# A change to a kernel

A Trainium2 kernel in Tile for eight cores. Each change is traced through the code before it is run; then its result is given, and at the end why.

## The inputs

From the reference program:

~~~python
D_MODEL = 1024
BATCH = 1
SEQ = 256
DEPTH = 1
DEC_BATCH = 1
DEC_SEQ = 2048
PAST_LEN = 128
GLA_HEADS = 4
GLA_WIDTH = D_MODEL // 2
GLA_DV = GLA_WIDTH // GLA_HEADS
GLA_DK = GLA_DV // 2
GLA_KWIDTH = GLA_HEADS * GLA_DK
GLA_GATE_RANK = 16
GLA_GATE_TAU = 16.0
GLA_CHUNK = 64
SGU_HEADS = 4
SGU_WIDTH = D_MODEL // 4
SGU_HEAD_DIM = SGU_WIDTH // SGU_HEADS
SGU_CHUNK = 128
POOL_WINDOWS = (2, 4, 8, 16)
POOL_GROUPS = len(POOL_WINDOWS)
POOL_WIDTH = D_MODEL // 4
POOL_GROUP_DIM = POOL_WIDTH // POOL_GROUPS
MIX_WIDTH = GLA_WIDTH + SGU_WIDTH + POOL_WIDTH
D_FF = ((8 * D_MODEL // 3 + 127) // 128) * 128
EPS = 1e-6
IN_PARTS = (GLA_KWIDTH, GLA_KWIDTH, GLA_WIDTH, GLA_WIDTH, 2 * GLA_GATE_RANK,
            SGU_WIDTH, SGU_WIDTH, POOL_WIDTH)
IN_WIDTH = sum(IN_PARTS)
IN_SPLITS = tuple(int(s) for s in np.cumsum(IN_PARTS)[:-1])
kernel_name = "hybrid_gla_sgu_pool_encoder"
_first_inputs = setup_float32
_narrow_inputs = setup_float32
~~~

The reference program's inputs, by name, type and shape, before any split over the cores:

~~~text
x_prompt: bfloat16 [1, 256, 1024]
x_sample: bfloat16 [1, 2048, 1024]
norm1_g: bfloat16 [1, 1024]
w_in: bfloat16 [1, 1024, 2336]
gla_gate_w2: bfloat16 [1, 2, 16, 256]
gla_gate_b: bfloat16 [1, 2, 256]
gla_norm_g: bfloat16 [1, 512]
sgu_ln_g: bfloat16 [1, 256]
sgu_ln_b: bfloat16 [1, 256]
sgu_w: bfloat16 [1, 4, 128, 128]
sgu_b: bfloat16 [1, 4, 128]
pool_w: bfloat16 [1, 4, 64, 64]
pool_scale: bfloat16 [1, 256]
w_o: bfloat16 [1, 1024, 1024]
norm2_g: bfloat16 [1, 1024]
w_ffn_in: bfloat16 [1, 1024, 5632]
conv_w: bfloat16 [1, 3, 2816]
conv_b: bfloat16 [1, 2816]
w_ffn_out: bfloat16 [1, 2816, 1024]
norm_f: bfloat16 [1024]
~~~

## The kernel

This version passes the check below. Parts that the changes do not touch are left out, as marked.

~~~python
import numpy as np
import ml_dtypes
import concourse.bass as bass
from concourse import libnrt, mybir
from concourse.kernels.custom_comms.mesh import (
    tile_mesh_allgather_device,
    tile_mesh_alltoall_device,
)
RG = [list(range(8))]
BF = mybir.dt.bfloat16
F32 = mybir.dt.float32
AF = mybir.ActivationFunctionType
OP = mybir.AluOpType
EPS = 1e-6
NT = 290
SB_ROW = 110
def input_shard_spec():
    return {}
def _consts():
    j = np.arange(128)[:, None]
    i = np.arange(128)[None, :]
    f = np.float32
# ... lines 23 to 48 left out
def _table():
    t = np.zeros((8, 128, 36), np.float32)
    for r in range(8):
        t[r, :, 0:8] = r > 0
        t[r, :, 8:16] = r < 7
        t[r, :, 16:24] = r > 0
        t[r, :, 24:32] = r < 7
        t[r, :, 32:36] = [r > 0, r < 7, r > 0, r < 7]
    return t
BW = 288 + 136 + 136
# ... lines 59 to 62 left out
            def m(src, t0, n, size):
                tt = t0 + np.arange(n)[None, :]
                ss = np.asarray(src)[:, None]
                lo, hi = np.maximum(tt - h, 0), np.minimum(tt + h, size)
                return ((ss >= lo) & (ss < hi)) / (hi - lo) - (ss == tt)
# ... lines 68 to 77 left out
def kernel(tc, ins, outs):
    nc = tc.nc
    V, S, G, T = nc.vector, nc.scalar, nc.gpsimd, nc.tensor
    x_p, x_s = ins["x_prompt"][0], ins["x_sample"][0]
    carr, coff = _consts()
    cdram = nc.inline_tensor(carr, name="ctab")
    tdram = nc.inline_tensor(_table(), name="rtab")
    bdram = nc.inline_tensor(_bands(), name="btab")
    PE, ACT, DVE = mybir.EngineType.PE, mybir.EngineType.Activation, mybir.EngineType.DVE
    from contextlib import ExitStack
    with ExitStack() as es:
# ... lines 89 to 91 left out
        def ps(shape, dt=F32, name="ps"):
            return pp.tile(shape, dt, tag="ps", name=name)
# ... lines 94 to 96 left out
        xs = cp.tile([128, 2, 1024], BF, name="xs")
        xm = cp.tile([128, 1024], BF, name="xm")
        xh = mp.tile([32, 1024], BF, name="xh")
        xc = mp.tile([128, 1024], BF, name="xc")
        cb = cp.tile([128, carr.shape[1]], BF, name="cb")
        tab = cp.tile([128, 36], F32, name="tab")
        bands = mp.tile([128, 4, BW], BF, name="bands")
        wz = cp.tile([128, 512], BF, name="wz")
        stg1 = mp.tile([128, 128], BF, name="stg1")
        stg = mp.tile([128, 128], BF, name="stg")
        eps = cp.tile([128, 1], F32, name="eps")
        w2a = mp.tile([33, 512], BF, name="w2a")
        lrT = mp.tile([33, 384], BF, name="lrT")
        hT = mp.tile([128, 8, 512], BF, name="hT")
        KD = mp.tile([128, 2, 2, 384], BF, name="KD")
        QP = mp.tile([128, 3, 2, 2, 2, 128], BF, name="QP")
        Vt = mp.tile([128, 3, 512], BF, name="Vt")
        SS = mp.tile([128, 8, 128], BF, name="SS")
# ... lines 115 to 118 left out
        V.memset(eps[:], EPS)
        V.memset(lrT[0:32, :], 0.0)
        V.memset(lrT[32:33, :], 1.0)
        V.memset(stg[:], 0.0)
        V.memset(xm[32:64, :], 0.0)
        V.memset(xm[64:128, :], 0.0)
        V.memset(KD[:, :, :, 288:384], 0.0)
        V.memset(hT[:, :, 320:384], 0.0)
        V.memset(SS[:, 0, 0:64], 0.0)
        V.memset(SS[:, 7, 64:128], 0.0)
        S.dma_start(out=stg1[0:8, :], in_=ins["norm1_g"][0].rearrange("(a b) -> a b", b=128))
        r_sp = nc.sync.partition_id()
        nc.sync.dma_start(out=xm[0:32, :], in_=x_p[bass.ds(r_sp * 32, 32), :])
        for t in range(2):
            nc.sync.dma_start(
                out=xs[:, t, :], in_=x_s[bass.ds(r_sp * 256 + t * 128, 128), :]
            )
        nc.sync.dma_start(out=cb[:], in_=cdram[:, :])
        r_g = nc.gpsimd.partition_id()
        r_v = nc.vector.partition_id()
        G.dma_start(out=xh[0:8, :], in_=x_s[bass.ds((r_g * 256 + 2040) % 2048, 8), :])
        G.dma_start(out=xh[8:16, :], in_=x_s[bass.ds((r_g * 256 + 256) % 2048, 8), :])
        G.dma_start(out=xh[16:24, :], in_=x_p[bass.ds((r_g * 32 + 248) % 256, 8), :])
        G.dma_start(out=xh[24:32, :], in_=x_p[bass.ds((r_g * 32 + 32) % 256, 8), :])
        G.memset(QP[:].rearrange("p a b c d e -> p (a b c d e)"), 0.0)
        G.memset(Vt[32:64, 2, :], 0.0)
        G.memset(Vt[64:128, 2, :], 0.0)
# ... lines 146 to 150 left out
        def wpiece(name):
            return wp.tile([128, 2048], BF, tag="w", name=name)
        def wload_cols(src, c0, name, gate=None):
            t = wpiece(name)
            v = t[:].rearrange("p (k n) -> p k n", k=8)
            d = nc.sync.dma_start(out=v, in_=src[:, :, c0 : c0 + 256])
            if gate is not None:
                after(d, gate)
            if src is w_1:
                n = len(ffn_loads)
                after(d, 1 if n < 11 else 2)
                ffn_loads.append(d)
            return v
        def wload_rows(src, k0, name, gate=None):
            t = wpiece(name)
            v = t[:].rearrange("p (k n) -> p k n", k=2)
            d = nc.sync.dma_start(out=v, in_=src[:, k0 : k0 + 2, :])
            if gate is not None:
                after(d, gate)
            return v
        wlr = mp.tile([128, 8, 32], BF, name="wlr")
        nc.sync.dma_start(out=wlr[:], in_=w_in[:, :, 1536:1568])
        for d in range(2):
            nc.sync.dma_start(
                out=w2a[16 * d : 16 * d + 16, 256 * d : 256 * d + 256],
                in_=ins["gla_gate_w2"][0, d],
            )
        nc.sync.dma_start(
            out=w2a[32:33, :],
            in_=ins["gla_gate_b"][:, :, :].rearrange("a d k -> a (d k)"),
        )
        nc.sync.dma_start(out=xc[:], in_=x_p[bass.ds((r_sp // 4) * 128, 128), :])
        wk = wload_cols(w_in, 256, "wk")
        wv = [wload_cols(w_in, 512, "wv0"), wload_cols(w_in, 768, "wv1")]
        wq = wload_cols(w_in, 0, "wq")
        wg = [wload_cols(w_in, 1024, "wg0"), wload_cols(w_in, 1280, "wg1")]
        wsr = mp.tile([128, 4, 128], BF, name="wsr")
        nc.sync.dma_start(out=wsr[:], in_=ins["sgu_w"][0].rearrange("h t s -> t h s"))
        wvs = wload_cols(w_in, 1824, "wvs")
        wxp = wload_cols(w_in, 2080, "wxp")
        wu = wload_cols(w_in, 1568, "wu")
        lnp = mp.tile([128, 2, 256], BF, name="lnp")
        pwr = mp.tile([128, 2, 64], BF, name="pwr")
        for src, out in ((ins["sgu_ln_g"], 0), (ins["sgu_ln_b"], 1)):
            nc.sync.dma_start(out=lnp[:, out, :], in_=src[:, :].partition_broadcast(128).rearrange("p a n -> p (a n)"))
        nc.sync.dma_start(out=pwr[:], in_=ins["pool_w"][0].rearrange("(q g) c d -> (g c) q d", g=2))
        nc.sync.dma_start(out=tab[:], in_=tdram[bass.ds(r_sp, 1), :, :].rearrange("a p n -> p (a n)"))
        nc.sync.dma_start(out=bands[:], in_=bdram[bass.ds(r_sp, 1), :, :].rearrange("a p (w n) -> p (a w) n", w=4))
        wo = [None] * 4
        def after(d, g):
            tc.add_manual_dep(
                d.ins,
                gates_[g].ins.name,
                mybir.DependencyInfo(mybir.DependencyClass.Sync, mybir.DependencyReason.DATA),
                reason="keep the queue free for the exchanges",
            )
        rows = {}
        n = 0
        for nm, src, cnt in (
            ("gng", ins["gla_norm_g"][0], 4),
            ("psc", ins["pool_scale"][0], 2),
            ("g2", ins["norm2_g"][0], 8),
            ("cbias", ins["conv_b"][0], 22),
            ("gf", ins["norm_f"][:], 8),
        ):
            G.dma_start(out=stg[n : n + cnt, :], in_=src.rearrange("(a b) -> a b", b=128))
            rows[nm] = n
            n += cnt
        G.dma_start(
            out=stg[n : n + 66, :],
            in_=ins["conv_w"][0].rearrange("t (a b) -> (t a) b", b=128),
        )
        rows["cw"] = n
        n += 66
        assert n == SB_ROW
        G.dma_start(out=stg[n : n + 4, :], in_=ins["sgu_b"][0])
        pwb = mp.tile([128, 2, 128], BF, name="pwb")
        G.memset(pwb[:], 0.0)
        MIX = cp.tile([128, 8, NT], BF, name="MIX")
        G.memset(MIX[:, :, 256:258], 0.0)
        def C(k):
            a, b = coff[k]
            return cb[:, a:b]
        ident, ones = C("id"), C("one")
        mo = tc.manual_schedule(engines={PE, ACT, DVE})
        mo.__enter__()
        def warm(n, cols=512):
            p = ps([128, 512])
            for _ in range(n):
                T.matmul(p[:, 0:cols], wz[:, 0:128], wz[:, 0:cols], start=True, stop=True)
        ss1 = cp.tile([128, 5], F32, name="ss1")
        rs1 = cp.tile([128, 5], F32, name="rs1")
        xn = mp.tile([128, 5, 1024], BF, name="xn")
        srcs = [xs[:, 0, :], xs[:, 1, :], xm[:], xc[:], xh[:]]
        def rstd(out, in_, tmp):
            S.activation(tmp, in_, AF.Ln, bias=eps[0 : in_.shape[0]])
            S.activation(out, tmp, AF.Exp, scale=-0.5)
        def norm1_sq(t, act=True):
            junk = sp.tile([128, 1024], BF, tag="junk", name="junk")
            s = srcs[t]
            n = s.shape[0]
            if act:
                S.activation(junk[0:n], s, AF.Square, scale=1.0 / 32, accum_out=ss1[0:n, t : t + 1])
            else:
                V.tensor_tensor_reduce(junk[0:n], s, s, 1.0 / 1024, 0.0, OP.mult, OP.add, ss1[0:n, t : t + 1])
        def norm1_rs(t):
            n = srcs[t].shape[0]
            lt = sp.tile([128, 1], F32, tag="lt", bufs=5, name="lt")
            rstd(rs1[0:n, t : t + 1], ss1[0:n, t : t + 1], lt[0:n])
        def norm1_xn(t):
            n = srcs[t].shape[0]
            V.tensor_scalar(xn[0:n, t, :], srcs[t], rs1[0:n, t : t + 1], None, OP.mult)
        warm(4)
        norm1_sq(2)
        norm1_sq(0)
        norm1_rs(0)
        norm1_rs(2)
        norm1_sq(1, False)
        norm1_xn(0)
        norm1_rs(1)
        norm1_xn(1)
        norm1_xn(2)
        warm(9)
        pst1 = ps([128, 128], BF)
        T.transpose(pst1[:], stg1[:], ident)
        vec1 = cp.tile([128, 8], F32, name="vec1")
        warm(2)
        pt4 = [ps([128, 2, 2, 128], BF) for _ in range(4)]
        ptm = ps([128, 8, 128], BF)
        def xT(t):
            for k in range(8):
                T.transpose(pt4[k // 2][:, k % 2, t, :], xn[:, t, 128 * k : 128 * k + 128], ident)
        xT(0)
        xT(1)
        for k in range(8):
            T.transpose(ptm[:, k, :], xn[:, 2, 128 * k : 128 * k + 128], ident)
        warm(3)
        V.tensor_copy(vec1[:], pst1[:, 0:8])
        def hev(k, act):
            src = pt4[k // 2][:, k % 2].rearrange("p a b -> p (a b)")
            if act:
                S.activation(hT[:, k, 0:256], src, AF.Copy, scale=vec1[:, k : k + 1])
            else:
                V.tensor_scalar(hT[:, k, 0:256], src, vec1[:, k : k + 1], None, OP.mult)
        for k in (4, 5, 6, 7):
            hev(k, True)
        for k in (0, 1, 2, 3):
            hev(k, False)
        V.tensor_tensor(
            hT[:, :, 256:288],
            ptm[:, :, 0:32],
            vec1[:].unsqueeze(2).to_broadcast([128, 8, 32]),
            OP.mult,
        )
        p = ps([32, 288])
        for i, k in enumerate((0, 4, 1, 5, 2, 6, 3, 7)):
            T.matmul(p[:], wlr[:, k, :], hT[:, k, 0:288], start=i == 0, stop=i == 7)
        kT = mp.tile([128, 2, 288], BF, name="kT")
        qT = mp.tile([128, 2, 288], BF, name="qT")
        def featmm(w, c0, n0=0, n1=288):
            p = ps([128, n1 - n0])
            for k in range(8):
                T.matmul(p[:], w[:, k, c0 : c0 + 128], hT[:, k, n0:n1], start=k == 0, stop=k == 7)
            return p
        norm1_sq(3, False)
        S.copy(lrT[0:32, 0:288], p[:])
        norm1_rs(3)
        norm1_xn(3)
        LA = mp.tile([128, 3, 512], BF, name="LA")
        pk0 = ps([128, 288])
        for k in range(4):
            T.matmul(pk0[:], wk[:, k, 0:128], hT[:, k, 0:288], start=k == 0, stop=False)
        zz, na = [], []
        for c in range(3):
            z = ps([128, 512])
            T.matmul(z[:], lrT[:, 128 * c : 128 * c + 128], w2a[:], start=True, stop=True)
            zz.append(z)
            na.append(sp.tile([128, 512], F32, tag="na", bufs=3, name="na"))
        for c in range(2):
            S.activation(na[c][:], zz[c][:], AF.Abs)
        V.tensor_scalar(na[2][:], zz[2][:], 0.0, None, OP.max)
        V.scalar_tensor_tensor(na[2][:], na[2][:], 2.0, zz[2][:], OP.mult, OP.subtract)
        def ze(c):
            S.activation(na[c][:], na[c][:], AF.Exp, scale=-1.0)
        def zl(c):
            S.activation(na[c][:], na[c][:], AF.Ln, bias=1.0)
        def zo(c):
            V.scalar_tensor_tensor(LA[:, c, :], zz[c][:], 0.0, na[c][:], OP.min, OP.subtract)
        for k in range(4, 8):
            T.matmul(pk0[:], wk[:, k, 0:128], hT[:, k, 0:288], start=False, stop=k == 7)
        ze(0)
        ze(1)
# ... lines 343 to 350 left out
        def vmm(c):
            n = 128 if c < 2 else 32
            p = ps([n, 512])
            for k in range(8):
                for hf in range(2):
                    T.matmul(
                        p[:, 256 * hf : 256 * hf + 256],
                        hT[:, k, 128 * c : 128 * c + n],
                        wv[hf][:, k, :],
                        start=(k == 0 and hf == 0),
# ... lines 361 to 364 left out
        def vev(c, p):
            n = 128 if c < 2 else 32
            S.copy(Vt[0:n, c, :], p[:])
        pv0 = vmm(0)
        zo(1)
        zo(2)
        E1 = mp.tile([128, 3, 2, 2, 128], BF, name="E1")
        E2 = mp.tile([128, 3, 2, 2, 128], BF, name="E2")
        XE = mp.tile([128, 3, 2, 2, 4], F32, name="XE")
        px = ps([128, 3, 4, 4])
        g4s = []
        for c in range(3):
            n = 128 if c < 2 else 32
            pg = ps([128, 4, n])
            for d in range(2):
# ... lines 380 to 394 left out
        def e1(c):
            g4, n = g4s[c]
            S.activation(E1[:, c, :, :, 0:n], g4, AF.Exp)
        KTM = mp.tile([128, 3, 4, 128], BF, name="KTM")
        KVs = mp.tile([128, 2, 4, 128], F32, name="KVs")
        SB = mp.tile([128, 8, 144], BF, name="SB")
        DS = cp.tile([128, 2, 2, 2], F32, name="DS")
        DH = cp.tile([128, 2, 8], BF, name="DH")
        DM = cp.tile([128, 2, 2], F32, name="DM")
        KVm = mp.tile([128, 2, 2, 128], F32, name="KVm")
        def span(c):
            return (128 * c, 128 * c + 128) if c < 2 else (256, 288)
        def kd(c):
            a, b = span(c)
            V.tensor_tensor(
                KD[:, :, :, a:b],
                kT[:, :, a:b].unsqueeze(1).to_broadcast([128, 2, 2, b - a]),
                E2[:, c, :, :, 0 : b - a],
                OP.mult,
            )
        def kt(c, cp_):
            pt = ps([128, 4, 128], BF)
            for dp in range(4):
                T.transpose(pt[:, dp, :], KD[:, dp // 2, dp % 2, 128 * c : 128 * c + 128], ident)
            cp_(KTM[:, c], pt[:])
# ... lines 420 to 446 left out
        def qp(c, hh):
            a, b = span(c)
            hs = slice(64 * hh, 64 * hh + 64)
            V.tensor_tensor(
                QP[hs, c, :, :, hh, 0 : b - a],
                qT[hs, :, a:b].unsqueeze(1).to_broadcast([64, 2, 2, b - a]),
                E1[hs, c, :, :, 0 : b - a],
                OP.mult,
            )
# ... lines 456 to 471 left out
        def sbd(d):
            first, last = (0, 1) if d == 0 else (1, 0)
            for q in range(2):
                dp = 2 * d + q
                V.scalar_tensor_tensor(
                    SB[:, :, d * 64 + q * 16 : d * 64 + q * 16 + 16],
                    KVs[:, first, dp, :].rearrange("p (r e) -> p r e", e=16),
                    XE[:, last, d, q, 0:1],
                    KVs[:, last, dp, :].rearrange("p (r e) -> p r e", e=16),
                    OP.mult,
                    OP.add,
                )
# ... lines 484 to 499 left out
        RB = mp.tile([128, 8, 144], BF, name="RB")
# ... lines 501 to 524 left out
        S.activation(qT[:, 1, :], pq1[:], AF.Copy, scale=0.125)
        def vc(nm, i):
            return vec[:, rows[nm] + i : rows[nm] + i + 1]
        DF = cp.tile([128, 8, 8], F32, name="DF")
        RBv, RBf, SSv = RB[:], DF[:], SS[:]
        def cap(v, off, dims):
            return bass.AP(v.tensor, v.offset + off, [list(v.ap[0])] + dims)
        def kvap(s):
            return cap(RBv, s * 144, [[(7 - 2 * s) * 144 + 64, 2], [1, 64]])
        hstate = []
        def horner(s):
            cur = sp.tile([128, 2, 4, 16], F32, tag="T", bufs=8, name="Tst")
# ... lines 537 to 540 left out
            else:
                tm = sp.tile([128, 2, 4, 16], F32, tag="Tm", name="Tm")
# ... lines 543 to 550 left out
        def horner_all():
            for s in range(7):
                yield from horner(s)
        hz = horner_all()
        def hstep(n=1):
            for _ in range(n):
                next(hz, None)
        gv = mp.tile([128, 3, 256], F32, name="gv")
        XPt = mp.tile([128, 3, 256], BF, name="XPt")
        gu = mp.tile([128, 2, 288], BF, name="gu")
        SG = mp.tile([128, 4, 288], BF, name="SG")
        bst = mp.tile([128, 3, 6], F32, name="bst")
        mv = mp.tile([128, 3, 2], F32, name="mv")
        AM = mp.tile([128, 2, 2, 2, 2, 128], BF, name="AM")
        AMp = mp.tile([128, 2, 2, 2, 32], BF, name="AMp")
        mfb = cb[:, coff["mf"][0] : coff["mb"][1]].rearrange("p (d i) -> p d i", d=2)
        def vsxp(c):
            p = ps([128, 2, 256])
            for j, w in enumerate((wvs, wxp)):
                a = 384 if c == 2 and j == 0 else 128 * c
                for k in range(8):
                    T.matmul(p[:, j, :], hT[:, k, a : a + 128], w[:, k, :], start=(k == 0 and j == 0), stop=k == 7, skip_group_check=True)
            S.activation(gv[:, c, :], p[:, 0, :], AF.Gelu_apprx_tanh)
            S.copy(XPt[:, c, :], p[:, 1, :])
        def bn(c):
            V.bn_stats(bst[:, c, :], gv[:, c, :])
        def bn2(c):
            V.bn_aggr(mv[:, c, :], bst[:, c, :])
        def gvn(c):
            V.scalar_tensor_tensor(gv[:, c, :], gv[:, c, :], mv[:, c, 0:1], lnp[:, 0, :], OP.subtract, OP.mult)
        scp = {}
        def score(c, q):
            p = ps([128, 2, 2, 128])
            for d in range(2):
                T.matmul(p[:, d], KD[:, d, q, 128 * c : 128 * c + 128], QP[:, c, d, q], start=True, stop=True)
            scp[c, q] = p
        def amask(c, q, d):
            V.tensor_tensor(AM[:, c, q, d], scp[c, q][:, d], mfb[:, d].unsqueeze(1).to_broadcast([128, 2, 128]), OP.mult)
        WST = mp.tile([128, 4, 128], BF, name="WST")
        WSP = mp.tile([128, 4, 32], BF, name="WSP")
        stgp = mp.tile([128, 32], BF, name="stgp")
        vec = cp.tile([128, 128], F32, name="vec")
        for m in range(4):
            p = featmm(wg[m // 2], 128 * (m % 2))
            S.activation(SG[:, m, :], p[:], AF.Silu)
        V.tensor_tensor(hT[:, :, 288:320], ph[:], vec1[:].unsqueeze(2).to_broadcast([128, 8, 32]), OP.mult)
        hstep(1)
        wo[2] = wload_rows(w_o, 4, "wo2", 0)
        wo[3] = wload_rows(w_o, 6, "wo3", 0)
        S.copy(WST[:], pw[:])
        hstep(20)
        SR = mp.tile([128, 8, 128], BF, name="SR")
# ... lines 603 to 629 left out
        SP = mp.tile([128, 3, 2, 2, 128], BF, name="SP")
        def srv(d, seg, q):
            o = d * 64 + seg * 32 + q * 16
            return SR[:, :, o : o + 16]
        for d in range(2):
            first = (0, 1)[d]
            for q in range(2):
                sp_i = S.activation(
                    SP[:, first, d, q, :].rearrange("p (r e) -> p r e", e=16), srv(d, 0, q), AF.Copy, scale=XE[:, first, d, q, 1:2]
                )
                G.tensor_scalar(
                    SP[:, 2, d, q, :].rearrange("p (r e) -> p r e", e=16), srv(d, 1, q), XE[:, 2, d, q, 1:2], None, OP.mult
                )
        AS, ASp = AM[:, :, :, 0], AMp[:, 0]
        for c in range(2):
            for q in range(2):
                G.tensor_tensor(AS[:, c, q], AM[:, c, q, 0], AM[:, c, q, 1], OP.add)
        G.tensor_tensor(
            ASp.rearrange("p q h i -> p (q h i)"),
            AMp[:, 0].rearrange("p q h i -> p (q h i)"),
            AMp[:, 1].rearrange("p q h i -> p (q h i)"),
            OP.add,
        )
        vsxp(1)
        vsxp(2)
        def umm(m):
            p = featmm(wu, 128 * m)
            S.activation(gu[:, m, :], p[:], AF.Gelu_apprx_tanh)
        umm(0)
        pdp = []
        PD = mp.tile([128, 2, 288], BF, name="PD")
        for m in range(2):
            p = ps([128, 288])
            for hf in range(2):
                w = 2 * m + hf
                hs = slice(64 * hf, 64 * hf + 64)
                xw = [XPt[:, c, 64 * w : 64 * w + 64] for c in range(3)]
                T.matmul(p[hs, :], xw[2], bands[:, w, 0:288], start=True, stop=False, skip_group_check=True)
                T.matmul(p[hs, 0:136], xw[0], bands[:, w, 288:424], start=False, stop=False, skip_group_check=True)
                T.matmul(p[hs, 120:256], xw[1], bands[:, w, 424:560], start=False, stop=True, skip_group_check=True)
            pdp.append(p)
        umm(1)
        pst = ps([128, 128], BF)
        T.transpose(pst[:], stg[:], ident)
        for d in range(2):
            last = (1, 0)[d]
            for q in range(2):
                V.scalar_tensor_tensor(
                    SP[:, last, d, q, :].rearrange("p (r e) -> p r e", e=16),
                    srv(d, 0, q),
                    DM[:, d, q : q + 1],
                    KVm[:, d, q, :].rearrange("p (r e) -> p r e", e=16),
                    OP.mult,
                    OP.add,
                )
        gates_.append(sp_i)
        for g in range(2):
            b = 64 * g
            G.tensor_copy(pwb[b : b + 64, :, b : b + 64], pwr[b : b + 64])
        wo[0] = wload_rows(w_o, 0, "wo0", 1)
        wo[1] = wload_rows(w_o, 2, "wo1", 1)
        V.tensor_copy(WSP[:], WST[:, :, bass.ds((r_v % 4) * 32, 32)])
        V.tensor_copy(stgp[:], stg[:, bass.ds((r_v % 4) * 32, 32)])
        for c in range(3):
            bn(c)
            bn2(c)
            gvn(c)
        for m in range(2):
            V.tensor_copy(PD[:, m, :], pdp[m][:])
        V.tensor_copy(vec[:], pst[:])
        for m in range(4):
            V.tensor_scalar(SG[:, m, :], SG[:, m, :], vc("gng", m), None, OP.mult)
        S.preload_act_table_set("natural_log_exp_and_others")
        rl = cp.tile([128, 3], F32, name="rl")
        lt3 = cp.tile([128, 3], F32, name="lt3")
        rstd(rl[:], mv[:, :, 1], lt3[:])
        VH = cp.tile([128, 3, 256], BF, name="VH")
        for m in range(2):
            p = ps([128, 288])
            T.matmul(p[:], pwb[:, m, :], PD[:, m, :], start=True, stop=True)
            V.tensor_scalar(MIX[:, 6 + m, 0:256], p[:, 0:256], vc("psc", m), None, OP.mult)
            V.tensor_scalar(MIX[:, 6 + m, 258:290], p[:, 256:288], vc("psc", m), None, OP.mult)
        for c in range(3):
            V.scalar_tensor_tensor(VH[:, c, :], gv[:, c, :], rl[:, c : c + 1], lnp[:, 1, :], OP.mult, OP.add)
        OPn = ps([128, 4, 32])
        Os = [ps([128, 2, 256]) for _ in range(2)]
        for q in range(2):
            o = Os[q]
            for c in range(2):
                cs = slice(128 * c, 128 * c + 128)
                for hh in range(2):
                    h = 2 * q + hh
                    T.matmul(o[:, hh, cs], Vt[:, c, 128 * h : 128 * h + 128], AS[:, c, q, hh, :], start=(c == 0 and hh == 0), stop=False, skip_group_check=True)
        for q in range(2):
            for hh in range(2):
                h = 2 * q + hh
                T.matmul(OPn[:, h, :], Vt[:, 2, 128 * h : 128 * h + 128], ASp[:, q, hh, :], start=h == 0, stop=False, skip_group_check=True)
        for q in range(2):
            for c in range(2):
                cs = slice(128 * c, 128 * c + 128)
                for d in range(2):
                    T.matmul(Os[q][:, :, cs], SP[:, c, d, q, :], QP[:, c, d, q], start=False, stop=(d == 1), skip_group_check=True)
        for q in range(2):
            for d in range(2):
                T.matmul(OPn[:, 2 * q : 2 * q + 2, :], SP[:, 2, d, q, :], QP[:, 2, d, q, :, 0:32], start=False, stop=(d == 1), skip_group_check=True)
        parts = [
            (Os[0], 512, 0, 2, MIX[:, 0:2, 0:256], slice(0, 256), "na"),
            (Os[1], 512, 2, 2, MIX[:, 2:4, 0:256], slice(0, 256), "na"),
            (OPn, 128, 0, 4, MIX[:, 0:4, 258:290], slice(256, 288), "rop"),
        ]
        NPRE = 4
        wops = []
        def wo_p1(m):
            ms = slice(128 * m, 128 * m + 128)
            p = ps([128, NT])
            for i, k in enumerate((6, 7)):
                T.matmul(p[:], wo[k // 2][:, k % 2, ms], MIX[:, k, :], start=i == 0, stop=False, skip_group_check=True)
            T.matmul(p[:, 0:128], xs[:, 0, ms], ident, start=False, stop=False, skip_group_check=True)
            T.matmul(p[:, 128:256], xs[:, 1, ms], ident, start=False, stop=False, skip_group_check=True)
            T.matmul(p[:, 258:290], xm[:, ms], ident[:, 0:32], start=False, stop=False, skip_group_check=True)
            wops.append(p)
        def wo_p2(m):
            ms = slice(128 * m, 128 * m + 128)
            for k in (4, 5):
                T.matmul(wops[m][:], wo[k // 2][:, k % 2, ms], MIX[:, k, :], start=False, stop=False, skip_group_check=True)
        sqo, psso, oy = [], [], []
        for o, n, h0, nh, _, cols, nm in parts:
            sq = sp.tile([128, n], BF, tag="osq" + nm, name="osq")
            S.activation(sq[:], o[:].rearrange("p h i -> p (h i)"), AF.Square, scale=128**-0.5)
            sqo.append(sq)
        def sgu(q):
            p = ps([128, 288])
            for c in range(3):
                a, b = span(c)
                T.matmul(p[:, a:b], C(f"sel{q}"), stg[:] if c < 2 else stgp[:], start=c == 0, stop=False, skip_group_check=True)
            for hh in range(2):
                h = 2 * q + hh
                hs = slice(64 * hh, 64 * hh + 64)
                for c in range(3):
                    a, b = span(c)
                    T.matmul(
                        p[hs, a:b],
                        VH[:, c, 64 * h : 64 * h + 64],
                        WST[:, h, :] if c < 2 else WSP[:, h, :],
                        start=False,
                        stop=True,
                        skip_group_check=True,
                    )
            V.tensor_tensor(MIX[:, 4 + q, 0:256], p[:, 0:256], gu[:, q, 0:256], OP.mult)
            V.tensor_tensor(MIX[:, 4 + q, 258:290], p[:, 256:288], gu[:, q, 256:288], OP.mult)
        def pss_(i):
            n = parts[i][1]
            pss = ps([128, n])
            T.matmul(pss[:], ones, sqo[i][:], start=True, stop=True)
            psso.append(pss)
        def oy_(i):
            o, n, h0, nh, _, cols, nm = parts[i]
            y = sp.tile([128, n], BF, tag="oy" + nm, name="oy")
            V.tensor_tensor(y[:].rearrange("p (h i) -> p h i", h=nh), o[:], SG[:, h0 : h0 + nh, cols], OP.mult)
            oy.append(y)
        los = []
        def ln_(i):
            n = parts[i][1]
            lo_ = sp.tile([128, n], F32, tag="l" + parts[i][6], name="lo")
            S.activation(lo_[:], psso[i][:], AF.Ln, bias=eps[:])
            los.append(lo_)
        def ex_(i):
            _, n, h0, nh, dst, cols, nm = parts[i]
            ro = sp.tile([128, n], BF, tag=nm, bufs=3 if n == 512 else 2, name="ro")
            S.activation(ro[:], los[i][:], AF.Exp, scale=-0.5)
            V.tensor_tensor(dst, oy[i][:].rearrange("p (h i) -> p h i", h=nh), ro[:].rearrange("p (h i) -> p h i", h=nh), OP.mult)
# ... lines 801 to 826 left out
        x1 = fp.tile([128, 8, NT], F32, name="x1")
        H2u = fp.tile([128, 8, NT], BF, name="H2u")
        H2a = fp.tile([128, 8, 292], BF, name="H2a")
        R2 = cp.tile([128, 292], F32, name="R2")
# ... lines 831 to 834 left out
        for m in range(8):
# ... lines 836 to 842 left out
            sq = sp.tile([128, NT], BF, tag="sq2", bufs=4, name="sq2")
# ... lines 844 to 852 left out
            if m in (1, 3, 5):
                sq = sp.tile([128, NT], BF, tag="sqp", bufs=3, name="sqp")
# ... lines 855 to 858 left out
        def pss_end():
            for i in (6, 7):
                T.matmul(pss[:], ones, sqs[i][:], start=False, stop=i == 7)
        ACTS = fp.tile([128, 22, NT], BF, name="ACTS")
        UP = fp.tile([128, 22, NT], BF, name="UP")
        LEAD = 6
        wup, wa = {}, {}
        def do_up(f):
            if f % 2 == 0:
                wup[f // 2] = wload_cols(w_1, 2816 + 128 * f, f"wup{f}")
            p = ps([128, NT])
            for k in range(8):
                T.matmul(p[:], wup[f // 2][:, k, 128 * (f % 2) : 128 * (f % 2) + 128], H2u[:, k, :], start=k == 0, stop=k == 7)
                if f == 0 and k == 3:
                    pss_end()
            if f:
                V.tensor_tensor(UP[:, f, :], p[:], R2[:, 1:291], OP.mult)
            return p
        conv = {}
        def do_a(f):
            if f % 2 == 0 and f // 2 not in wa:
                wa[f // 2] = wload_cols(w_1, 128 * f, f"wa{f}")
            p = ps([128, 292])
            for k in range(8):
                T.matmul(p[:], wa[f // 2][:, k, 128 * (f % 2) : 128 * (f % 2) + 128], H2a[:, k, :], start=k == 0, stop=k == 7)
            a = sp.tile([128, 292], BF, tag="fa", name="fa")
            V.tensor_tensor(a[:], p[:], R2[:], OP.mult)
            t = sp.tile([128, NT], F32, tag="ft", name="ft")
            S.activation(t[:], a[:, 1:291], AF.Identity, bias=vc("cbias", f), scale=vc("cw", 22 + f))
            conv[f] = a, t
        def do_s(f):
            a, t = conv[f]
            V.scalar_tensor_tensor(t[:], a[:, 0:290], vc("cw", f), t[:], OP.mult, OP.add)
            V.scalar_tensor_tensor(t[:], a[:, 2:292], vc("cw", 44 + f), t[:], OP.mult, OP.add)
            s = sp.tile([128, NT], BF, tag="fs", name="fs")
            S.activation(s[:], t[:], AF.Silu)
            (V if f > 19 else G).tensor_tensor(ACTS[:, f, :], s[:], UP[:, f, :], OP.mult)
        pu = do_up(0)
        lt2 = fp.tile([128, NT], F32, name="lt2")
        S.activation(lt2[:], pss[:], AF.Ln, bias=eps[:])
        S.activation(R2[:, 1:257], lt2[:, 0:256], AF.Exp, scale=-0.5)
        S.activation(R2[:, 259:291], lt2[:, 258:290], AF.Exp, scale=-0.5)
        ED = fp.tile([128, 8, 4], BF, name="ED")
        for e, col in enumerate((0, 255, 258, 289)):
            V.tensor_scalar(ED[:, :, e], H2u[:, :, col], R2[:, col + 1 : col + 2], None, OP.mult)
        V.tensor_tensor(UP[:, 0, :], pu[:], R2[:, 1:291], OP.mult)
        ER = fp.tile([128, 8, 32], BF, name="ER")
# ... lines 906 to 912 left out
        for col, dr, e in ((0, 7, 1), (257, 1, 0), (258, 7, 3), (291, 1, 2)):
            er_i = V.tensor_copy(
                H2a[:, :, col : col + 1].rearrange("p k a -> p a k"),
                ER[:, bass.ds((r_v + dr) % 8, 1), :].rearrange("p a (k e) -> p a k e", e=4)[:, :, :, e],
            )
        gates_.append(er_i)
        for f in range(4, LEAD):
            do_up(f)
        def do_f(f):
            do_a(f)
            if f:
                do_s(f - 1)
            if f + LEAD < 22:
                do_up(f + LEAD)
        for f in range(22 - LEAD):
            do_f(f)
        for f in range(22 - LEAD, 22):
            if f % 2 == 0:
                wa[f // 2] = wload_cols(w_1, 128 * f, f"wa{f}")
        w2t = [wload_rows(w_2, 2 * i, f"w2_{i}") for i in range(11)]
        GR = ((0, 128), (128, 194), (194, 242), (242, 290))
        ots = []
        psm = ps([128, 4])
        def w2_mm(P, off, m, gi, ks):
            g0, g1 = GR[gi]
            for k in ks:
                T.matmul(
                    P[:, off, :],
                    w2t[k // 2][:, k % 2, 128 * m : 128 * m + 128],
                    ACTS[:, k, g0:g1],
                    start=(k == 0 and off == 0),
                    stop=k == 21,
                    skip_group_check=True,
                )
        def w2_post(gi, m, p, pT):
            n = GR[gi][1] - GR[gi][0]
            x2 = sp.tile([128, n], F32, tag="x2", bufs=4, name="x2")
            V.tensor_tensor(x2[:], p, x1[:, m, GR[gi][0] : GR[gi][1]], OP.add)
            if gi < 2:
                xg = sp.tile([128, n], BF, tag="xg", bufs=8, name="xg")[:]
                sq = sp.tile([128, n], BF, tag="sqf", bufs=6, name="sqf")[:]
            else:
                xg, sq = XC[:, 0, m % 4], XC[:, 1, m % 4]
            V.tensor_scalar(xg[:, 0:n], x2[:], vc("gf", m), None, OP.mult)
            S.activation(sq[:, 0:n], x2[:], AF.Square, scale=1.0 / 32)
            return gi, m, xg, sq, pT
        nfin = [0, 0, 0, 0]
        def w2_fin(gi, m, xg, sq, pT):
            first, last = nfin[gi] == 0, nfin[gi] == 7
            nfin[gi] += 1
            n = GR[gi][1] - GR[gi][0]
            w = 128 if gi >= 2 else n
            T.matmul(psm[0:w, gi : gi + 1], sq, ones[:, 0:1], start=first, stop=last, skip_group_check=True)
            if len(pT) == 1:
                T.transpose(pT[0][:, 128 * m : 128 * m + 128], xg, ident)
            else:
                T.transpose(pT[m // 4][:, 128 * (m % 4) : 128 * (m % 4) + 128], xg, ident)
            if last:
                lt = sp.tile([128, 1], F32, tag="lt", name="ltf")
                rs = sp.tile([128, 1], F32, tag="rsf", name="rsf")
                rstd(rs[0:n], psm[0:n, gi : gi + 1], lt[0:n])
                ot = fp.tile([n, 1024], BF, name=f"ot{gi}")
                if len(pT) == 1:
                    post_ot.append((ot, pT[0], rs, n))
                else:
                    V.tensor_scalar(ot[:, 0:512], pT[0][0:n, :], rs[0:n], None, OP.mult)
                    S.activation(ot[:, 512:1024], pT[1][0:n, :], AF.Copy, scale=rs[0:n])
                ots.append(ot)
        pend, post_ot = [], []
        XC = fp.tile([128, 2, 4, 128], BF, name="XC")
        G.memset(XC[:].rearrange("p a b c -> p (a b c)"), 0.0)
        def half(i, h):
            ot, p, rs, n = post_ot[i]
            c = slice(512 * h, 512 * h + 512)
            S.activation(ot[:, c], p[0:n, c], AF.Copy, scale=rs[0:n])
        def fin(n):
            for _ in range(n):
                if pend:
                    w2_fin(*pend.pop(0))
        PA = [ps([128, 4, 128]) for _ in range(2)]
        def mm_a(m, k0, k1):
            w2_mm(PA[m % 2], m // 2, m, 0, range(k0, k1))
        K1, K2 = 12, 19
        for i, f in enumerate(range(22 - LEAD, 22)):
            do_f(f)
            mm_a(i, 0, K1)
        do_s(21)
        S.preload_act_table_set("natural_log_exp_and_others")
        pT0 = [ps([128, 1024], BF)]
        for m in range(LEAD, 8):
            mm_a(m, 0, K1)
        for m in range(6):
            mm_a(m, K1, K2)
        def post_a(m):
            pend.append(w2_post(0, m, PA[m % 2][:, m // 2, :], pT0))
        PB = [ps([128, 4, 66]) for _ in range(2)]
        pT1 = [ps([66, 1024], BF)]
        def mm_b(m):
            w2_mm(PB[m % 2], m // 2, m, 1, range(22))
        def post_b(m):
            pend.append(w2_post(1, m, PB[m % 2][:, m // 2, :], pT1))
        for m, k in ((0, K2), (7, K1), (6, K1), (1, K2), (2, K2)):
            mm_a(m, k, 22)
            post_a(m)
        fin(2)
        mm_b(0)
        fin(3)
        for m in (3, 4):
            mm_a(m, K2, 22)
            post_a(m)
        post_b(0)
        mm_b(1)
        mm_a(5, K2, 22)
        post_a(5)
        pend.sort(key=lambda e: e[0])
        fin(2)
        post_b(1)
        mm_b(2)
        fin(1)
        post_b(2)
        mm_b(3)
        fin(2)
        half(0, 0)
        half(0, 1)
        post_b(3)
        mm_b(4)
        fin(1)
        post_b(4)
        for m in range(5, 8):
            mm_b(m)
            fin(1)
            post_b(m)
        for gi in (2, 3):
            PC = [ps([128, 4, 48]) for _ in range(2)]
            pT2 = [ps([128, 1024], BF)] if gi == 2 else [ps([128, 512], BF) for _ in range(2)]
            for m in range(8):
                w2_mm(PC[m % 2], m // 2, m, gi, range(22))
                fin((1, 1, 0, 1, 1, 1, 2, 1)[m])
                if m in (2, 3):
                    half(gi - 1, m - 2)
                pend.append(w2_post(gi, m, PC[m % 2][:, m // 2, :], pT2))
        fin(2)
        assert not pend
        mo.__exit__(None, None, None)
        ev = [fp.tile([n, 8, 1024], BF, name=f"ev{i}") for i, n in enumerate((128, 114, 48))]
        evs = [ev[0][:], ev[1][0:66], ev[1][66:114], ev[2][:]]
        o_p, o_s = outs[0][0], outs[1][0]
        with tc.collective(replica_groups=RG, shared_outs=[e[:] for e in ev], sems=8) as cc:
            for arm in tc.SwitchCoreId([mybir.EngineType.Pool], n=256):
                rank = arm.logical % 8
                def phys(r):
                    return libnrt.logical_to_physical_core_id(arm.logical - rank + r, arm.node_id_4, trn_type="TRN2")
                pa = libnrt.PhysicalAddress.from_phys(phys(0))
                def mask(r):
                    return libnrt.get_dma_mask_from_physical(phys(r), phys(0))
                for gi in range(4 if rank else 0):
                    cc.remote_dma(
                        evs[gi][:, rank, :],
                        ots[gi][:],
                        remote_sem=cc.sems[2 * gi + rank // 4],
                        pid=pa.pnc,
                        routing_id=pa.rid,
                        dma_engine_mask=mask(rank),
                    )
                if rank == 0:
                    cc.wait_entry_barrier(synchronizes=[e[:] for e in ev])
                    for gi in range(4):
                        for hf in range(2):
                            tot = sum(bin(mask(r)).count("1") for r in range(max(1, 4 * hf), 4 * hf + 4))
                            cc.wait_inc(cc.sems[2 * gi + hf], tot, acquire=[evs[gi][:, max(1, 4 * hf) : 4 * hf + 4, :]])
            with tc.If(r_sp == 0):
                osv = o_s.rearrange("(r t) d -> t r d", r=8)
                opv = o_p.rearrange("(r t) d -> t r d", r=8)
                for gi, (a, b) in enumerate(GR):
                    e = min(b, 256)
                    for h in range(3):
                        rr = (slice(0, 1), slice(1, 4), slice(4, 8))[h]
                        src = evs[gi][:, rr] if h else ots[gi][:].unsqueeze(1)
                        nc.sync.dma_start(out=osv[a:e, rr], in_=src[0 : e - a])
                        if b > 256:
                            nc.sync.dma_start(out=opv[0:32, rr], in_=src[258 - a : 290 - a])
~~~

## The check

Each version is built for the chip and then run in the instruction-level simulator with its race detector on. The run must end, and the outputs must be finite and agree with the reference within bounds. A version can fail by a data race, a semaphore race, a deadlock, NaN or inf, wrong values, a read of memory that it has not written, or a refusal by the build. The simulator fills memory that was never written with NaN and refuses most reads of bytes that still belong to an earlier tile. Tile gives a tile its slot at its first write; tiles of one tag take their slots in the order in which the code first writes them, while other ready work may be reordered; a deadlock over slots is found when the kernel is built.

## Change 1, to the kernel above

~~~diff
--- before.py
+++ after.py
@@ -128,11 +128,11 @@
         V.memset(SS[:, 7, 64:128], 0.0)
         S.dma_start(out=stg1[0:8, :], in_=ins["norm1_g"][0].rearrange("(a b) -> a b", b=128))
         r_sp = nc.sync.partition_id()
-        nc.sync.dma_start(out=xm[0:32, :], in_=x_p[bass.ds(r_sp * 32, 32), :])
         for t in range(2):
             nc.sync.dma_start(
                 out=xs[:, t, :], in_=x_s[bass.ds(r_sp * 256 + t * 128, 128), :]
             )
+        nc.sync.dma_start(out=xm[0:32, :], in_=x_p[bass.ds(r_sp * 32, 32), :])
         nc.sync.dma_start(out=cb[:], in_=cdram[:, :])
         r_g = nc.gpsimd.partition_id()
         r_v = nc.vector.partition_id()
@@ -261,15 +261,13 @@
             n = srcs[t].shape[0]
             V.tensor_scalar(xn[0:n, t, :], srcs[t], rs1[0:n, t : t + 1], None, OP.mult)
         warm(4)
-        norm1_sq(2)
         norm1_sq(0)
         norm1_rs(0)
-        norm1_rs(2)
         norm1_sq(1, False)
         norm1_xn(0)
         norm1_rs(1)
         norm1_xn(1)
-        norm1_xn(2)
+        norm1_sq(2)
         warm(9)
         pst1 = ps([128, 128], BF)
         T.transpose(pst1[:], stg1[:], ident)
@@ -282,9 +280,10 @@
                 T.transpose(pt4[k // 2][:, k % 2, t, :], xn[:, t, 128 * k : 128 * k + 128], ident)
         xT(0)
         xT(1)
+        warm(4)
         for k in range(8):
             T.transpose(ptm[:, k, :], xn[:, 2, 128 * k : 128 * k + 128], ident)
-        warm(3)
+        warm(1)
         V.tensor_copy(vec1[:], pst1[:, 0:8])
         def hev(k, act):
             src = pt4[k // 2][:, k % 2].rearrange("p a b -> p (a b)")
@@ -294,17 +293,25 @@
                 V.tensor_scalar(hT[:, k, 0:256], src, vec1[:, k : k + 1], None, OP.mult)
         for k in (4, 5, 6, 7):
             hev(k, True)
-        for k in (0, 1, 2, 3):
-            hev(k, False)
+            if k == 5:
+                norm1_rs(2)
+        hev(0, False)
+        hev(1, False)
+        norm1_xn(2)
+        hev(2, False)
+        hev(3, False)
         V.tensor_tensor(
             hT[:, :, 256:288],
             ptm[:, :, 0:32],
             vec1[:].unsqueeze(2).to_broadcast([128, 8, 32]),
             OP.mult,
         )
-        p = ps([32, 288])
+        p = ps([32, 256])
         for i, k in enumerate((0, 4, 1, 5, 2, 6, 3, 7)):
-            T.matmul(p[:], wlr[:, k, :], hT[:, k, 0:288], start=i == 0, stop=i == 7)
+            T.matmul(p[:], wlr[:, k, :], hT[:, k, 0:256], start=i == 0, stop=i == 7)
+        plm = ps([32, 32])
+        for k in range(8):
+            T.matmul(plm[:], wlr[:, k, :], hT[:, k, 256:288], start=k == 0, stop=k == 7)
         kT = mp.tile([128, 2, 288], BF, name="kT")
         qT = mp.tile([128, 2, 288], BF, name="qT")
         def featmm(w, c0, n0=0, n1=288):
@@ -313,7 +320,8 @@
                 T.matmul(p[:], w[:, k, c0 : c0 + 128], hT[:, k, n0:n1], start=k == 0, stop=k == 7)
             return p
         norm1_sq(3, False)
-        S.copy(lrT[0:32, 0:288], p[:])
+        S.copy(lrT[0:32, 0:256], p[:])
+        S.copy(lrT[0:32, 256:288], plm[:])
         norm1_rs(3)
         norm1_xn(3)
         LA = mp.tile([128, 3, 512], BF, name="LA")
@@ -650,12 +658,15 @@
             AMp[:, 1].rearrange("p q h i -> p (q h i)"),
             OP.add,
         )
+        pst = ps([128, 128], BF)
+        T.transpose(pst[:], stg[:], ident)
         vsxp(1)
         vsxp(2)
         def umm(m):
             p = featmm(wu, 128 * m)
             S.activation(gu[:, m, :], p[:], AF.Gelu_apprx_tanh)
         umm(0)
+        umm(1)
         pdp = []
         PD = mp.tile([128, 2, 288], BF, name="PD")
         for m in range(2):
@@ -668,9 +679,6 @@
                 T.matmul(p[hs, 0:136], xw[0], bands[:, w, 288:424], start=False, stop=False, skip_group_check=True)
                 T.matmul(p[hs, 120:256], xw[1], bands[:, w, 424:560], start=False, stop=True, skip_group_check=True)
             pdp.append(p)
-        umm(1)
-        pst = ps([128, 128], BF)
-        T.transpose(pst[:], stg[:], ident)
         for d in range(2):
             last = (1, 0)[d]
             for q in range(2):
@@ -689,28 +697,21 @@
         wo[0] = wload_rows(w_o, 0, "wo0", 1)
         wo[1] = wload_rows(w_o, 2, "wo1", 1)
         V.tensor_copy(WSP[:], WST[:, :, bass.ds((r_v % 4) * 32, 32)])
+        V.tensor_copy(vec[:], pst[:])
         V.tensor_copy(stgp[:], stg[:, bass.ds((r_v % 4) * 32, 32)])
         for c in range(3):
             bn(c)
             bn2(c)
             gvn(c)
+        for m in range(4):
+            V.tensor_scalar(SG[:, m, :], SG[:, m, :], vc("gng", m), None, OP.mult)
         for m in range(2):
             V.tensor_copy(PD[:, m, :], pdp[m][:])
-        V.tensor_copy(vec[:], pst[:])
-        for m in range(4):
-            V.tensor_scalar(SG[:, m, :], SG[:, m, :], vc("gng", m), None, OP.mult)
         S.preload_act_table_set("natural_log_exp_and_others")
         rl = cp.tile([128, 3], F32, name="rl")
         lt3 = cp.tile([128, 3], F32, name="lt3")
         rstd(rl[:], mv[:, :, 1], lt3[:])
         VH = cp.tile([128, 3, 256], BF, name="VH")
-        for m in range(2):
-            p = ps([128, 288])
-            T.matmul(p[:], pwb[:, m, :], PD[:, m, :], start=True, stop=True)
-            V.tensor_scalar(MIX[:, 6 + m, 0:256], p[:, 0:256], vc("psc", m), None, OP.mult)
-            V.tensor_scalar(MIX[:, 6 + m, 258:290], p[:, 256:288], vc("psc", m), None, OP.mult)
-        for c in range(3):
-            V.scalar_tensor_tensor(VH[:, c, :], gv[:, c, :], rl[:, c : c + 1], lnp[:, 1, :], OP.mult, OP.add)
         OPn = ps([128, 4, 32])
         Os = [ps([128, 2, 256]) for _ in range(2)]
         for q in range(2):
@@ -724,6 +725,13 @@
             for hh in range(2):
                 h = 2 * q + hh
                 T.matmul(OPn[:, h, :], Vt[:, 2, 128 * h : 128 * h + 128], ASp[:, q, hh, :], start=h == 0, stop=False, skip_group_check=True)
+        for m in range(2):
+            p = ps([128, 288])
+            T.matmul(p[:], pwb[:, m, :], PD[:, m, :], start=True, stop=True)
+            V.tensor_scalar(MIX[:, 6 + m, 0:256], p[:, 0:256], vc("psc", m), None, OP.mult)
+            V.tensor_scalar(MIX[:, 6 + m, 258:290], p[:, 256:288], vc("psc", m), None, OP.mult)
+        for c in range(3):
+            V.scalar_tensor_tensor(VH[:, c, :], gv[:, c, :], rl[:, c : c + 1], lnp[:, 1, :], OP.mult, OP.add)
         for q in range(2):
             for c in range(2):
                 cs = slice(128 * c, 128 * c + 128)
@@ -930,7 +938,7 @@
             if f % 2 == 0:
                 wa[f // 2] = wload_cols(w_1, 128 * f, f"wa{f}")
         w2t = [wload_rows(w_2, 2 * i, f"w2_{i}") for i in range(11)]
-        GR = ((0, 128), (128, 194), (194, 242), (242, 290))
+        GR = ((162, 290), (96, 162), (48, 96), (0, 48))
         ots = []
         psm = ps([128, 4])
         def w2_mm(P, off, m, gi, ks):
@@ -966,7 +974,7 @@
             if len(pT) == 1:
                 T.transpose(pT[0][:, 128 * m : 128 * m + 128], xg, ident)
             else:
-                T.transpose(pT[m // 4][:, 128 * (m % 4) : 128 * (m % 4) + 128], xg, ident)
+                T.transpose(pT[m // 5][:, 128 * (m % 5) : 128 * (m % 5) + 128], xg, ident)
             if last:
                 lt = sp.tile([128, 1], F32, tag="lt", name="ltf")
                 rs = sp.tile([128, 1], F32, tag="rsf", name="rsf")
@@ -975,8 +983,8 @@
                 if len(pT) == 1:
                     post_ot.append((ot, pT[0], rs, n))
                 else:
-                    V.tensor_scalar(ot[:, 0:512], pT[0][0:n, :], rs[0:n], None, OP.mult)
-                    S.activation(ot[:, 512:1024], pT[1][0:n, :], AF.Copy, scale=rs[0:n])
+                    V.tensor_scalar(ot[:, 0:640], pT[0][0:n, :], rs[0:n], None, OP.mult)
+                    S.activation(ot[:, 640:1024], pT[1][0:n, :], AF.Copy, scale=rs[0:n])
                 ots.append(ot)
         pend, post_ot = [], []
         XC = fp.tile([128, 2, 4, 128], BF, name="XC")
@@ -1011,23 +1019,25 @@
             w2_mm(PB[m % 2], m // 2, m, 1, range(22))
         def post_b(m):
             pend.append(w2_post(1, m, PB[m % 2][:, m // 2, :], pT1))
-        for m, k in ((0, K2), (7, K1), (6, K1), (1, K2), (2, K2)):
+        for m, k in ((0, K2), (7, K1), (6, K1), (1, K2)):
             mm_a(m, k, 22)
             post_a(m)
+        mm_b(0)
         fin(2)
-        mm_b(0)
-        fin(3)
-        for m in (3, 4):
+        for m in (2, 3):
             mm_a(m, K2, 22)
             post_a(m)
+        fin(2)
         post_b(0)
         mm_b(1)
-        mm_a(5, K2, 22)
-        post_a(5)
+        for m in (4, 5):
+            mm_a(m, K2, 22)
+            post_a(m)
         pend.sort(key=lambda e: e[0])
         fin(2)
         post_b(1)
         mm_b(2)
+        fin(1)
         fin(1)
         post_b(2)
         mm_b(3)
@@ -1044,7 +1054,7 @@
             post_b(m)
         for gi in (2, 3):
             PC = [ps([128, 4, 48]) for _ in range(2)]
-            pT2 = [ps([128, 1024], BF)] if gi == 2 else [ps([128, 512], BF) for _ in range(2)]
+            pT2 = [ps([128, 1024], BF)] if gi == 2 else [ps([128, n], BF) for n in (640, 384)]
             for m in range(8):
                 w2_mm(PC[m % 2], m // 2, m, gi, range(22))
                 fin((1, 1, 0, 1, 1, 1, 2, 1)[m])
~~~

### Trace

1. Hunks in order.
 - H1: on the SP queue, the `xm[0:32]` load moves behind the two `xs` loads.
 - H2: `norm1_sq(2)` moves behind `norm1_xn(1)`; `norm1_rs(2)` and `norm1_xn(2)` leave this place (`ss1`, `rs1`, `xn[:, 2]`).
 - H3: `warm(4)` goes in before the `ptm` transposes; `warm(3)` becomes `warm(1)` (tag "ps").
 - H4: `norm1_rs(2)` goes after `hev(5, True)` and `norm1_xn(2)` after `hev(1, False)`; `p` shrinks to [32, 256] and a new `plm` [32, 32] takes columns 256:288.
 - H5: two copies into `lrT`.
 - H6: `pst` transposed before `vsxp(1)`; `umm(1)` before the pool matmuls.
 - H7: the `vec` copy and the `SG` scaling come earlier; the `pwb` matmuls and `VH` go behind the first `Os`/`OPn` matmuls.
 - H8: `GR` becomes ((162, 290), (96, 162), (48, 96), (0, 48)).
 - H9: the last group's transposes are split 640/384.
 - H10: the `mm_a`, `mm_b`, `fin` calls are re-ordered.

2. H1. `xm[0:32]` is written by the DMA before `norm1_sq(2)` reads `xm[:]`; rows 32:128 are zeroed by `V.memset(xm[32:64, :], 0.0)` and its neighbour. Every reader comes later in the code, so the generated semaphores cover it. Closed.

3. H2 to H4, statistics of tile 2. `norm1_sq(2)` writes `ss1[:, 2]` on ACT. `norm1_rs(2)` comes after `hev(5, True)`, reads that and writes `rs1[:, 2]`. `norm1_xn(2)` runs `V.tensor_scalar(xn[0:n, t, :], srcs[t], rs1[0:n, t : t + 1], None, OP.mult)` with t = 2, n = 128. This chain is in the right order within itself.

4. Who reads `xn[:, 2]`, and where? The reader is `T.transpose(ptm[:, k, :], xn[:, 2, 128 * k : 128 * k + 128], ident)`, k = 0..7. After the change the code order is: `norm1_xn(0)`, `norm1_xn(1)`, `norm1_sq(2)`, `warm(9)`, the `pst1` transpose, `xT(0)`, `xT(1)`, `warm(4)`, the eight `ptm` transposes, `warm(1)`, the `vec1` copy, `hev(4..7, True)` with `norm1_rs(2)`, `hev(0)`, `hev(1)`, `norm1_xn(2)`. The eight reads therefore come before the only write of `xn[:, 2]`.

5. Could an earlier line write these bytes? `xn = mp.tile([128, 5, 1024], BF, name="xn")` has no memset in the printed lines. Before the transposes `xn` is written only by `norm1_xn(0)` (index 0) and `norm1_xn(1)` (index 1); `norm1_xn(3)` is later and goes to index 3. Left-out lines 115 to 118 and 146 to 150 stand before the line that creates `xn`, and no gap lies between its creation and the `ptm` loop. So index 2 is unwritten at k = 0, k = 4 and k = 7 alike.

6. Could the transposes be made to wait for the later write anyway? Dependencies are recorded per instruction from the history of accesses as the code is traced. At the transposes there is no earlier writer of `xn[:, 2]` to wait for. When `norm1_xn(2)` is traced, it becomes a write after those reads and is ordered behind them. PE, ACT and DVE stand under `manual_schedule`, and PE has the eight transposes ahead of its `plm` and `featmm` matmuls. The read is therefore ordered before the write, not racing it. `xn` has its slot already from `norm1_xn(0)`, so this is not a tile without a slot.

7. What follows from the read: the bytes of `xn[:, 2]` were never written, and unwritten memory holds NaN. A transpose sends the data through the PE against the identity, as the Trainium skill states for the PE transpose (`out = in.T @ identity`), so `ptm` takes NaN. `ptm[:, :, 0:32]` is multiplied by `vec1` into `hT[:, :, 256:288]`, then feeds `plm` and all `featmm` columns 256:288. If nothing stops the run at the read, NaN spreads to the prompt rows.

8. H4/H5, `plm`. Eight matmuls with `start=k == 0` form one closed group in its own "ps" tile; `S.copy(lrT[0:32, 256:288], plm[:])` fills the rest of `lrT[0:32, 0:288]`. Columns 288:384 are zeroed earlier. Closed. In "ps", `pst1`, four `pt4`, `ptm` and one warm tile make 7 live; the count of buffers is left out, while a core has 8 banks of 2 KiB per partition. No cycle shows: the transposes wait on nothing from DVE for index 2.

9. H6/H7. `pst` is written before the `vec` copy; `vec` before `vc("gng", m)` and `vc("psc", m)`. `PD` is copied before the `pwb` matmuls. `VH` follows `rl` and `gv`, and `sgu`, its reader, is defined and used later. The `pwb` matmuls use tiles other than `OPn` and `Os`, so no accumulation group is cleared by their `start=True`. Closed.

10. H8. Group sizes are 128, 66, 48, 48, as for `evs`. Group 0 has a = 162, e = 256: `src[0:94]` to rows 162:256, and `src[258 - a : 290 - a]` = `src[96:128]` to the 32 prompt rows. The other groups have b ≤ 96 < 256. All 256 sample rows are covered once. Closed.

11. H9. m = 0..4 give columns 0..640 of `pT[0]`; m = 5..7 give `m % 5` = 0..2, columns 0..384 of `pT[1]`. 640 bf16 are 1280 bytes, inside one 2 KiB bank. Closed.

12. H10, `pend`. Four posts give 4; `fin(2)` leaves 2; `a2`, `a3` give 4; `fin(2)` leaves 2; `b0`, `a4`, `a5` give 5; sorted, `fin(2)` leaves 3; `b1` gives 4; two `fin(1)` leave `b0`, `b1`. All eight group-0 entries are finished before group 1 starts in `psm`, so the group-1 `start` clears no open sum; `post_ot[0]` exists at `half(0, 0)`. At most 5 `sqf` tiles are live against 6 buffers, and 5 `xg` against 8. Closed.

13. Weighing. One fault stands: the transposes of `xn[:, 2]` precede its only write, certainly on every schedule, and near the start of the kernel. No race, deadlock or illegal operand was found ahead of it. The first thing met should be a read of never-written memory; the same fault seen one step later would be NaN in `ptm`, which is the next most likely label.

Verdict before the run: it reads memory that it has not written, or goes out of bounds (chance of passing: 4 in 100).

### Result

The version produced NaN or inf.

~~~text
concourse.bass_interp.WorkerFailure: Worker process crashed during simulation: 1 (exit code 1), 2 (exit code 1), 3 (exit code 1), 4 (exit code 1), 5 (exit code 1), 6 (exit code 1), 7 (exit code 1), 8 (exit code 1)
Worker 1 raised bass_rust.NonfiniteError: ps_247 has 32768 nan elements, 100%
(The other workers' errors are in this exception's `raised`, and on stderr.)
~~~

## Trying a fix

Steps 4 to 7 found this fault. The 32768 elements fit 128 * 8 * 32, the `ptm[:, :, 0:32]` read with `vec1`; `ps_247` names only a "ps" tile, so that match is likely. The repair must put the eight `ptm` transposes behind the delayed `norm1_xn(2)`.

~~~diff
--- before.py
+++ after.py
@@ -282,7 +282,4 @@
         xT(1)
         warm(4)
-        for k in range(8):
-            T.transpose(ptm[:, k, :], xn[:, 2, 128 * k : 128 * k + 128], ident)
-        warm(1)
         V.tensor_copy(vec1[:], pst1[:, 0:8])
         def hev(k, act):
@@ -299,4 +296,7 @@
         hev(1, False)
         norm1_xn(2)
+        for k in range(8):
+            T.transpose(ptm[:, k, :], xn[:, 2, 128 * k : 128 * k + 128], ident)
+        warm(1)
         hev(2, False)
         hev(3, False)
~~~

The transposes now follow the write of `xn[:, 2]` and still precede the multiply that reads `ptm`. PE waits for DVE there, but the four `hev` calls on ACT, `hev(0)` and `hev(1)` need only `xT(0)`, `xT(1)` and `vec1`, so no cycle arises. At most `pst1`, four `pt4`, `ptm` and two warm tiles share tag "ps", none of them blocking. The main doubt is a later fault among the re-ordered calls that the NaN hid; the recount of `pend` and the tail shows none. Chance of passing: 89 in 100.

The patched version passed the check.

The run confirms that with the eight transposes behind `norm1_xn(2)` the program passes; the patched version was not run on a chip. It does not settle that `ps_247` is `ptm`. The patch cures the fault and keeps the delayed statistics, but the transposes now also wait on DVE behind `hev(0, False)` and `hev(1, False)`. `warm(1)` moved without need. Restoring `norm1_xn(2)` ahead of the loop, with its statistics, would give up the delay.

## Why change 1 failed

Tile derives dependencies from accesses already traced, so a read written before its only writer has nothing to wait for, and the later write is ordered behind it. Here that read is the eight transposes of `xn[:, 2]`, and the check's NaN fill makes the unwritten bytes show as NaN in `ptm`. In the kernel before the change, `norm1_xn(2)` stood before the transposes.

A chip would be harmed as well, by the printed code. The normalised prompt rows would never reach `ptm`, and whatever SBUF held would go through `hT[:, :, 256:288]` into the prompt columns (not run).

The trace in hindsight. The forecast was right in its cause: steps 4 and 5 decided it. The report came one stage later than step 13 ranked it. "The first thing met should be a read of never-written memory" is false as to the report: that read was not refused, and the run stopped on NaN in a "ps" tile, likely `ptm`, as step 7 allowed.

Step 10 is false in "The other groups have b ≤ 96 < 256": `GR` holds (96, 162), so b reaches 162, still below 256; its conclusion stands. Step 8 left the "ps" buffer count open because that line is left out. The patched version settles that doubt only for its own order.

To carry over. When a change moves a producer later in Tile code, check that every reader of that slice is moved behind it as well, since a read traced before the only write gets no wait on that write.
